# A change to a kernel

A Trainium2 kernel in raw Bass. Each change is traced through the code before it is run; then its result is given, and at the end why.

## The inputs

From the reference program:

~~~python
D_MODEL = 1024
BATCH = 1
SEQ = 512
DEPTH = 1
DEC_BATCH = 1
DEC_SEQ = 512
PAST_LEN = 128
GRID_W = 64
N_MIXERS = 3
EPS = 1e-6
NA_HEADS = 16
NA_HEAD_DIM = D_MODEL // NA_HEADS
NA_MAX_KH = 8
NA_KW = 16
POOL_WINDOWS = (2, 4, 8, 16)
POOL_GROUPS = 4
POOL_GROUP_DIM = D_MODEL // POOL_GROUPS
GLA_HEADS = 4
GLA_DK = D_MODEL // 2
GLA_DV = D_MODEL
GLA_HEAD_K = GLA_DK // GLA_HEADS
GLA_HEAD_V = GLA_DV // GLA_HEADS
GLA_GATE_RANK = 16
GLA_GATE_TAU = 16.0
GLA_CHUNK = 64
GLA_IN_WIDTH = 2 * GLA_DK + 2 * GLA_DV + 2 * GLA_GATE_RANK
N_EXPERTS = 16
EC_CAPACITY = 2
D_EXPERT = 2048
kernel_name = 'hybrid_bidir_encoder_na_pool_gla_ec'
_drawn_inputs = setup_inputs
def setup_inputs(seed: int = 0) -> dict:
    key = jax.random.key(seed)
    ks = jax.random.split(key, 24)
    n_a, n_b, n_c = _mixer_counts()
    nrm = jax.random.normal
    f32 = jnp.float32
    return {
        'x_prompt': nrm(ks[0], (BATCH, SEQ, D_MODEL), f32),
        'x_sample': nrm(ks[1], (DEC_BATCH, DEC_SEQ, D_MODEL), f32),
        'norm_mix_g': 1.0 + 0.02 * nrm(ks[2], (DEPTH, D_MODEL), f32),
        'norm_ffn_g': 1.0 + 0.02 * nrm(ks[3], (DEPTH, D_MODEL), f32),
        'final_norm_g': 1.0 + 0.02 * nrm(ks[4], (D_MODEL,), f32),
        'na_w_qkv': nrm(ks[5], (n_a, D_MODEL, 3 * D_MODEL), f32) * D_MODEL ** -0.5,
        'na_rpb': 0.02 * nrm(ks[6], (n_a, NA_HEADS, 2 * NA_MAX_KH - 1, 2 * NA_KW - 1), f32),
        'na_w_o': nrm(ks[7], (n_a, D_MODEL, D_MODEL), f32) * D_MODEL ** -0.5,
        'pool_w': nrm(ks[8], (n_b, POOL_GROUPS, POOL_GROUP_DIM, POOL_GROUP_DIM), f32) * POOL_GROUP_DIM ** -0.5,
        'pool_scale': 1.0 + 0.02 * nrm(ks[9], (n_b, D_MODEL), f32),
        'gla_w_in': nrm(ks[10], (n_c, D_MODEL, GLA_IN_WIDTH), f32) * D_MODEL ** -0.5,
        'gla_w_gate_f': nrm(ks[11], (n_c, GLA_GATE_RANK, GLA_DK), f32) * GLA_GATE_RANK ** -0.5,
        'gla_b_gate_f': 0.1 * nrm(ks[12], (n_c, GLA_DK), f32),
        'gla_w_gate_b': nrm(ks[13], (n_c, GLA_GATE_RANK, GLA_DK), f32) * GLA_GATE_RANK ** -0.5,
        'gla_b_gate_b': 0.1 * nrm(ks[14], (n_c, GLA_DK), f32),
        'gla_norm_g': 1.0 + 0.02 * nrm(ks[15], (n_c, GLA_DV), f32),
        'gla_w_o': nrm(ks[16], (n_c, GLA_DV, D_MODEL), f32) * GLA_DV ** -0.5,
        'router_w': nrm(ks[17], (DEPTH, D_MODEL, N_EXPERTS), f32) * D_MODEL ** -0.5,
        'moe_w_gate': nrm(ks[18], (DEPTH, N_EXPERTS, D_MODEL, D_EXPERT), f32) * D_MODEL ** -0.5,
        'moe_w_up': nrm(ks[19], (DEPTH, N_EXPERTS, D_MODEL, D_EXPERT), f32) * D_MODEL ** -0.5,
        'moe_w_down': nrm(ks[20], (DEPTH, N_EXPERTS, D_EXPERT, D_MODEL), f32) * D_EXPERT ** -0.5,
    }
def setup_inputs(seed=0):
    import zlib
    import numpy as np
    out = dict(_drawn_inputs(seed))
    spreads = {}
    factors = {'norm_mix_g': 5.91, 'norm_ffn_g': 3.479, 'final_norm_g': 2.87, 'na_rpb': 7.863}
    for name, (base, spread) in spreads.items():
        noise = np.random.default_rng([zlib.crc32(name.encode()), seed]).standard_normal(out[name].shape)
        drawn = base * np.exp(spread * noise) if base else spread * noise
        out[name] = __import__('jax').numpy.asarray(drawn.astype(out[name].dtype))
    for name, factor in factors.items():
        out[name] = (out[name] * factor).astype(out[name].dtype)
    return out
~~~

## The kernel

This version passes the check below. Parts that the changes do not touch are left out, as marked.

~~~python
import numpy as np
import concourse.bass as bass
from concourse import mybir
from contextlib import ExitStack
F32 = mybir.dt.float32
F32R = mybir.dt.float32r
U32 = mybir.dt.uint32
ALU = mybir.AluOpType
ACT = mybir.ActivationFunctionType
AX = mybir.AxisListType
P = 128
D = 1024
T = 512
TRUNKS = 2
GRID_W = 64
ROWS = T // GRID_W
# ... lines 17 to 19 left out
HD = D // HEADS
E = 16
# ... lines 22 to 26 left out
TILES = T // P
QCOLS = GRID_W // TILES
WIN = 2 * P
WIN_COL = [min(max(QCOLS * i - KW // 2, 0), GRID_W - WIN // ROWS) for i in range(TILES)]
KIND = [0, 1, 1, 2]
GROUP = 4
GROUPS = HEADS // GROUP
GC = GROUP * HD
RAW_SLOTS = 8
SLOTS = 4
PAIR = 2048
HALF = F // 2
BANK = 512
LINE = 512
FRONT_Q = TRUNKS * GROUPS
GU_PAIRS = 8
D_PAIRS = 4
OUT_JOBS = [(f"w{n}", b) for n, b in enumerate((0, 1, 5, 0, 1, 5, 0, 1))]
STAGES = {
    "pre": [("q0", 0), ("q1", 1), ("k0", 0), ("k1", 1)],
    "first": [("v0", 5), ("v1", 0), ("q0", 1), ("q1", 5), ("k0", 0), ("k1", 1), ("t0", 5), ("t1", 0)],
    "inner": [("v0", 1), ("v1", 5), *OUT_JOBS, ("q0", 5), ("q1", 0), ("k0", 1), ("t0", 5), ("t1", 0), ("k1", 1)],
    "last": [("v0", 1), ("v1", 5), *OUT_JOBS, ("t0", 5), ("t1", 0),
             *[(f"o{n}", b) for n, b in enumerate((1, 5, 0, 1, 5, 0, 1, 5))]],
}
PAIRS = [("q", 0), ("k", 0), ("v", 0), ("q", 1), ("k", 1), ("v", 1), ("w", 0), ("q", 2), ("k", 2), ("v", 2), ("w", 1),
# ... lines 53 to 59 stand in the diff
def stage_name(g):
    return {0: "first", GROUPS - 1: "last"}.get(g, "inner") if isinstance(g, int) else "inner"
def jobs_before(b, g, bank):
    pre, first, inner, last = (sum(k == bank for _, k in STAGES[n]) for n in ("pre", "first", "inner", "last"))
    at = b * (pre + first + (GROUPS - 2) * inner + last)
    if g is None:
        return at
    return at + pre + {"first": 0, "inner": first + (g - 1) * inner, "last": first + (GROUPS - 2) * inner}[stage_name(g)]
def turn(b, g, job):
    jobs = STAGES["pre" if g is None else stage_name(g)]
    at = [n for n, _ in jobs].index(job)
    bank = jobs[at][1]
# ... lines 72 to 80 stand in the diff
    wo_v = w_o.rearrange("(k p) n -> p k n", p=P)
    with ExitStack() as ctx:
        def sb(name, shape, dt=F32):
            return ctx.enter_context(nc.sbuf_tensor(name, shape, dt))
        def sem(name):
            return ctx.enter_context(nc.semaphore(name))
        ident = sb("ident", [P, P])
        rw = sb("rw", [P, KC, E])
        aff = sb("aff", [P, TILES, TRUNKS * E])
# ... lines 90 to 100 stand in the diff
        rinv = sb("rinv", [P, 2, TILES])
        lstat = sb("lstat", [P, TRUNKS, 3, TILES])
        topv = sb("topv", [TRUNKS * E, CAP])
        topi = sb("topi", [TRUNKS * E, CAP], U32)
        topt = sb("topt", [TRUNKS * E, 3, CAP], U32)
        gv = sb("gv", [TRUNKS * E, 2, CAP])
# ... lines 107 to 113 stand in the diff
            ut_high = front.enter_context(nc.sbuf_tensor("ut_high", [P, KC * T], F32R, align_bytes=LINE))
            ut_rest = front.enter_context(nc.sbuf_tensor("ut_rest", [P, KC * T], F32R, align_bytes=LINE))
        xt_high, xt_rest = sb_line("xt_high", [P, D], F32R), sb_line("xt_rest", [P, D], F32R)
        ht_high, ht_rest = sb_line("ht_high", [P, D], F32R), sb_line("ht_rest", [P, D], F32R)
        raw_more = sb_line("raw_more", [P, 2, PAIR])
        raw = sb_line("raw", [P, SLOTS, PAIR])
        w_high = sb_line("w_high", [P, SLOTS, PAIR], F32R)
        w_rest = sb_line("w_rest", [P, SLOTS, PAIR], F32R)
        xh = sb_line("xh", [P, TILES, D])
# ... lines 123 to 133 stand in the diff
        o = early[:, 6 * T:8 * T].rearrange("p (i n) -> p i n", i=TILES)
        scores = arena[:, 3, :].rearrange("p (i k) -> p i k", i=TILES)
        pt = arena[:, 2, :]
        rt = (v[:, :, :].rearrange("p i n -> p (i n)"), arena[:, 1, :])
        squares_junk = arena[:, 3, :]
        affw = v_off[0:TRUNKS * E, 0:2, :].rearrange("e a n -> e (a n)")
        xg = xh[:, 0, :]
        raws = [raw[:, j, :] for j in range(SLOTS)] + [raw_more[:, 0, :], raw_more[:, 1, :],
                                                       early[:, 0:PAIR], early[:, PAIR:2 * PAIR]]
# ... lines 143 to 152 stand in the diff
        const_in = sem("const_in")
        rw_in = sem("rw_in")
        bias_in = [sem(f"bias_in{s}") for s in range(2)]
        xe_in = [[sem(f"xe_in{b}{i}") for i in range(TILES)] for b in range(TRUNKS)]
        xh_in = sem("xh_in")
        grow_in = sem("grow_in")
        full = {k: sem(f"full{k}") for k in (0, 1, 5)}
        free = {k: sem(f"free{k}") for k in (0, 1, 5)}
        raw_in = [sem(f"raw_in{j}") for j in range(RAW_SLOTS)]
        voff_in = sem("voff_in")
        h_out = sem("h_out")
        u_out = sem("u_out")
        gathered = sem("gathered")
        scattered = sem("scattered")
        ys_free = sem("ys_free")
        h_in = [sem(f"h_in{c}") for c in range(TRUNKS)]
        y_out = sem("y_out")
        high_done = sem("high_done")
        rest_done = sem("rest_done")
        pair_used = sem("pair_used")
        zeros_done = sem("zeros_done")
        ssq_xa, ssq_xd = sem("ssq_xa"), sem("ssq_xd")
        ssq_f = sem("ssq_f")
        rstd_x = sem("rstd_x")
        rstd_f = sem("rstd_f")
        ssq_h = sem("ssq_h")
        rstd_done = sem("rstd_done")
        var_done = sem("var_done")
        sdev_done = sem("sdev_done")
# ... lines 182 to 204 left out
        aff_done = sem("aff_done")
        afft_mm = sem("afft_mm")
        top_step = sem("top_step")
        top_done = sem("top_done")
        route_mm = sem("route_mm")
        route_done = sem("route_done")
# ... lines 211 to 221 stand in the diff
        ys_done = sem("ys_done")
        fin_done = sem("fin_done")
        block = ctx.enter_context(nc.Block())
        def body_q(e, i):
            return FRONT_Q + GU_PAIRS // SLOTS + (2 * (GU_PAIRS + D_PAIRS) // SLOTS) * e + i // SLOTS
        def body_turn(e, i):
            return GU_PAIRS // RAW_SLOTS + (2 * (GU_PAIRS + D_PAIRS) // RAW_SLOTS) * e + i // RAW_SLOTS
        def pairs_before(e):
            return SLOTS * (body_q(e, 0) - FRONT_Q)
# ... lines 231 to 240 left out
        def _(sp):
            def load(q, j, src):
                if not (isinstance(q, int) and q == 0):
                    sp.wait_ge(rest_done, SLOTS * (q - 1) + j + 1)
                sp.dma_start(raw[:, j, :].rearrange("p (k n) -> p k n", k=src.shape[1]), src).then_inc(raw_in[j], 16)
# ... lines 246 to 250 left out
            def load_pair(e, i, src):
                sp.wait_ge(rest_done, SLOTS * (body_q(e, i) - RAW_SLOTS // SLOTS) + i % SLOTS + 1)
                r = i % RAW_SLOTS
                sp.dma_start(raws[r].rearrange("p (k n) -> p k n", k=src.shape[1]), src).then_inc(raw_in[r], 16)
            def load_first(i):
                if i < SLOTS:
                    return load(FRONT_Q, i, gate_up_rows(0, 0, i))
                if i < SLOTS + 2:
                    sp.wait_ge(voff_in, 32 * TRUNKS * GROUPS)
                elif i == SLOTS + 2:
                    sp.wait_ge(s_mm, HEADS * TRUNKS)
                else:
                    wait_full(sp, TRUNKS - 1, GROUPS - 1, "t1")
                src = gate_up_rows(0, 0, i)
                sp.dma_start(raws[i].rearrange("p (k n) -> p k n", k=src.shape[1]), src).then_inc(raw_in[i], 16)
            def load_nth(n):
# ... lines 267 to 269 left out
                if what == "w":
                    src = wo_v[:, 2 * g:2 * g + 2, :]
                else:
                    c = "qkv".index(what) * D + g * GC
                    src = wqkv_v[:, :, c:c + GC]
                load(n // SLOTS, n % SLOTS, src)
            def load_bias(A):
                if A >= TRUNKS * HEADS:
                    return
                if A >= 2:
                    sp.wait_ge(max_done, TILES * (A - 1))
                sp.dma_start(bias_sb[:, A % 2, :, :].rearrange("p a k -> p (a k)"),
                             bias[(A % HEADS) * P:(A % HEADS + 1) * P, :]).then_inc(bias_in[A % 2], 16)
            for i in range(TILES):
                sp.dma_start(early_t[:, i, :], x[i * P:(i + 1) * P, :]).then_inc(xe_in[0][i], 16)
            sp.dma_start(ident[:, :], identity).then_inc(const_in, 16)
            sp.dma_start(g_col[:, :], g_mix).then_inc(const_in, 16)
            for n in range(SLOTS):
                load_nth(n)
            sp.dma_start(gf_col[:, :], g_ffn_col).then_inc(rw_in, 16)
            sp.dma_start(rw[:, :, :], router_w.rearrange("(k p) e -> p k e", p=P)).then_inc(rw_in, 16)
            load_bias(0)
            load_bias(1)
            for n in range(SLOTS, 2 * SLOTS):
                load_nth(n)
            for b in range(TRUNKS):
                n = len(PAIRS) * b + 2 * SLOTS
# ... lines 297 to 306 left out
            def load_run(e, i, rows_of, of, h, count):
                for jj in range(count):
                    load_pair(e, i + jj, rows_of(of, h, jj))
            with sp.Fori(0, E - 1) as e:
                load_run(e, 0, gate_up_rows, e, 1, GU_PAIRS)
                load_run(e, GU_PAIRS, down_rows, e, 0, D_PAIRS)
                load_run(e, GU_PAIRS + D_PAIRS, gate_up_rows, e + 1, 0, GU_PAIRS)
                load_run(e, 2 * GU_PAIRS + D_PAIRS, down_rows, e, 1, D_PAIRS)
# ... lines 315 to 329 stand in the diff
                pool.dma_start(grow[:, :], g.broadcast_to([P, D])).then_inc(grow_in, 16)
            def rows_of(buf, dram, b, lo=0, hi=TILES):
                return buf[:, lo:hi, :], dram[b * T + lo * P:b * T + hi * P, :].rearrange("(i p) d -> p i d", p=P)
            pool.wait_ge(xe_in[0][TILES - 1], 16)
            pool.dma_start(*rows_of(xh, x, 0)).then_inc(xh_in, 16)
            load_grow(g_ffn)
            for b in range(TRUNKS):
# ... lines 337 to 339 left out
                if b:
                    pool.wait_ge(u_out, 32 * b)
                    pool.wait_ge(h_out, 16 * b)
                    pool.dma_start(*rows_of(xh, x, b)).then_inc(xh_in, 16)
                if b + 1 < TRUNKS:
                    pool.wait_ge(s_mm, HEADS * (b + 1))
                    for i in range(TILES):
                        if i == TILES - 1:
                            wait_full(pool, b, GROUPS - 1, "t1")
                        pool.dma_start(early_t[:, i, :], x[(b + 1) * T + i * P:(b + 1) * T + (i + 1) * P, :]).then_inc(xe_in[b + 1][i], 16)
                for k in full:
                    pool.wait_ge(free[k], jobs_before(b + 1, None, k))
                out, src = rows_of(xh, h_dram, b)
                pool.dma_start(src, out).then_inc(h_out, 16)
                pool.wait_ge(grow_in, 16)
                for i in range(TILES):
                    pool.wait_ge(scaled, TILES * b + i + 1)
                    nc.gpsimd.tensor_tensor(arena[:, i, :], arena[:, i, :], grow[:, :], ALU.mult).then_inc(xs_done, 1)
                    if i % 2:
                        pool.wait_ge(xs_done, TILES * b + i + 1)
                        out, src = rows_of(arena, u_dram, b, i - 1, i + 1)
                        pool.dma_start(src, out).then_inc(u_out, 16)
            load_grow(g_fin)
            def gather(e):
                pool.indirect_dma_start(xg, None, u_dram, bass.IndirectOffsetOnAxis(ap=rows[:, e:e + 1], axis=0)).then_inc(gathered, 16)
            pool.sem_inc(ys_free, 1)
            pool.wait_ge(u_out, 32 * TRUNKS)
# ... lines 367 to 373 stand in the diff
                    gather(e + 1)
                if e:
                    pool.wait_ge(scattered, 16 * e)
                    pool.sem_inc(ys_free, 1)
                pool.wait_ge(ys_done, e + 2)
# ... lines 379 to 388 stand in the diff
                act.wait_ge(raw_in[j], 16 * (q + 1))
                nc.scalar.copy(w_high[:, j, :], raw[:, j, :]).then_inc(high_done, 1)
            def square(c, src, i, junk, done):
                nc.scalar.activation(junk, src[:, i, :], ACT.Square, accum_out=ssq[:, TILES * c + i:TILES * c + i + 1]).then_inc(done, 1)
            def root(c):
                act.wait_ge(var_done, c + 1)
                nc.scalar.activation(sdev[:, TILES * c:TILES * (c + 1)], var[:, TILES * c:TILES * (c + 1)], ACT.Sqrt).then_inc(sdev_done, 1)
            def exponentials(A, hh):
                act.wait_ge(nmx_done, A + hh + 1)
                for i in range(TILES):
                    nc.scalar.activation(scores[:, i, :], scores[:, i, :], ACT.Exp, bias=nmx[:, hh % 2, i:i + 1],
                                         accum_out=psum_row[:, hh % 2, i:i + 1]).then_inc(exp_done, 1)
            def copy_pt(A, hh):
                act.wait_ge(pt_mm, A + hh + 1)
                nc.scalar.copy(pt[:, 512:1024], bank(3)).then_inc(pt_act, 1)
            def copy_v(b, g, part):
                k = wait_full(act, b, g, f"v{part}")
                nc.scalar.copy(v[:, 2 * part:2 * part + 2, :].rearrange("p i n -> p (i n)"), bank(k)).then_inc(free[k], 1)
            def shift_v(b, g):
                wait_copied(act, b, g, "v0")
                wait_copied(act, b, g, "v1")
                act.dma_start(v_off[0:HD, :, :], v[HD:P, 0:TILES - 1, :]).then_inc(voff_in, 16)
                act.dma_start(v_off[HD:P, :, :], v[0:HD, 1:TILES, :]).then_inc(voff_in, 16)
# ... lines 412 to 415 left out
            def split_ot(b, g):
                for f in range(2):
                    k = wait_full(act, b, g, f"t{f}")
                    nc.scalar.copy(ot_high[:, f, :], bank(k)).then_inc(oth_done, 1)
            def next_high(b, g, what, last_job, q):
                wait_full(act, b, g, last_job)
                high(q, SLOT["pre" if g is None else stage_name(g)][what])
# ... lines 423 to 427 left out
            def split_x(b):
                for kc in range(KC):
                    act.wait_ge(xt_front, KC * b + kc + 1)
                    nc.scalar.activation(ut_high[:, kc * T:(kc + 1) * T], bank(NORM_BANKS[kc % 4]), ACT.Copy,
                                         scale=g_col[:, kc:kc + 1]).then_inc(uth_done, 1)
# ... lines 433 to 436 left out
            def h_squares(b, i):
                wait_copied(act, b, GROUPS - 1, f"o{2 * i}")
                wait_copied(act, b, GROUPS - 1, f"o{2 * i + 1}")
                if i:
                    act.wait_ge(ssq_h, TILES * b + i)
                square(TRUNKS + b, xh, i, squares_junk, ssq_h)
            def copy_h(b, i):
                act.wait_ge(rt_mm, TILES * b + i + 1)
                nc.scalar.copy(rt[i % 2][:, 0:BANK], bank(ROUTER_BANKS[i % 2])).then_inc(rt_act, 1)
            def scale_h(b):
                act.wait_ge(rstd_done, b + 1)
                act.wait_ge(rt_used, TILES * (b + 1))
                for i in range(TILES):
                    at = TILES * (TRUNKS + b) + i
                    nc.scalar.activation(arena[:, i, :], xh[:, i, :], ACT.Copy, scale=rstd[:, at:at + 1]).then_inc(scaled, 1)
# ... lines 452 to 519 left out
            def step_silu(s, used_by_gate_up):
                act.wait_ge(pair_used, used_by_gate_up)
                nc.scalar.activation(silu, bank(0, 2), ACT.Silu).then_inc(silu_done, 1)
            def rows_high(e):
                act.wait_ge(xt_mm, e + 1)
                nc.scalar.copy(xt_high[:, :], bank(6, 2)).then_inc(xth_done, 1)
            def hidden_high(s):
                act.wait_ge(ht_mm, s + 1)
                nc.scalar.copy(ht_high[:, :], bank(6, 2)).then_inc(hth_done, 1)
            def result(e, used_by_down):
                act.wait_ge(pair_used, used_by_down)
                act.wait_ge(ys_free, e + 1)
                nc.scalar.activation(ys, bank(4, 2), ACT.Copy, scale=gate_w[:, bass.ds(e, 1)]).then_inc(ys_done, 1)
            def highs(e, lo, hi):
                for i in range(lo, hi):
                    q, before = (FRONT_Q + i // SLOTS, 0) if e is None else (body_q(e, i), body_turn(e, i))
                    act.wait_ge(pair_used, SLOTS * (q - FRONT_Q - 1) + i % SLOTS + 1)
                    act.wait_ge(raw_in[i % RAW_SLOTS], 16 * ((FRONT_Q if i % RAW_SLOTS < SLOTS else 0) + before + 1))
                    nc.scalar.copy(w_high[:, i % SLOTS, :], raws[i % RAW_SLOTS]).then_inc(high_done, 1)
            rows_high(0)
            highs(None, SLOTS, GU_PAIRS)
            highs(0, 0, AHEAD)
            step_silu(0, GU_PAIRS)
            highs(0, AHEAD, HT_AFTER)
            hidden_high(0)
            with act.Fori(0, E - 1) as e:
                highs(e, HT_AFTER, 12)
                step_silu(2 * e + 1, pairs_before(e) + GU_PAIRS)
                rows_high(e + 1)
                highs(e, 12, 12 + HT_AFTER)
# ... lines 550 to 594 stand in the diff
                nc.vector.reciprocal(newt[:, 0, cols], sdev[:, cols]).then_inc(norm_step, 1)
                dve.wait_ge(norm_step, n + 1)
                nc.vector.tensor_tensor(newt[:, 1, cols], newt[:, 0, cols], newt[:, 0, cols], ALU.mult).then_inc(norm_step, 1)
                dve.wait_ge(norm_step, n + 2)
                nc.vector.tensor_tensor(newt[:, 2, cols], newt[:, 1, cols], var[:, cols], ALU.mult).then_inc(norm_step, 1)
# ... lines 600 to 606 stand in the diff
                nc.vector.scalar_tensor_tensor(out=dst[:, i, :], in0=src[:, i, :], scalar=rstd[:, TILES * c + i:TILES * c + i + 1],
                                               in1=grow[:, :], op0=ALU.mult, op1=ALU.mult).then_inc(done, 1)
            def biased(A, b, g, hh):
                dve.wait_ge(s_mm, A + hh + 1)
                dve.wait_ge(bias_in[hh % 2], 16 * (HEADS // 2 * b + GROUP // 2 * g + hh // 2 + 1))
                nc.vector.memset(nmx[:, hh % 2, :], 0.0)
                for i in range(TILES):
                    nc.vector.tensor_tensor_reduce(out=scores[:, i, :], in0=ps[:, 6 * BANK + i * WIN:6 * BANK + (i + 1) * WIN],
                                                   in1=bias_sb[:, hh % 2, KIND[i], :], scale=1.0, scalar=-3e38, op0=ALU.add,
                                                   op1=ALU.max, accum_out=mx[:, hh % 2, i:i + 1]).then_inc(max_done, 1)
                dve.wait_ge(max_done, TILES * (A + hh + 1))
                nc.vector.tensor_scalar(nmx[:, hh % 2, :], mx[:, hh % 2, :], -1.0, None, ALU.mult).then_inc(nmx_done, 1)
# ... lines 619 to 621 left out
            def output(A, hh):
# ... lines 623 to 626 left out
                nc.vector.tensor_tensor(o[:, :, hh * HD:(hh + 1) * HD],
                                        bank(4)[:, 0:TILES * HD].rearrange("p (i n) -> p i n", i=TILES),
                                        rinv[:, s, :].rearrange("p (i a) -> p i a", a=1).broadcast_to([P, TILES, HD]), ALU.mult).then_inc(o_done, 1)
# ... lines 630 to 632 left out
            def split_ot(b, g):
                for f in range(2):
                    k, _ = turn(b, g, f"t{f}")
                    dve.wait_ge(oth_done, 2 * (GROUPS * b + g) + f + 1)
                    nc.vector.tensor_tensor(ot_rest[:, f, :], bank(k), ot_high[:, f, :].bitcast(F32), ALU.subtract).then_inc(free[k], 1)
            def add_out(b, g, what, lo, hi):
                for n in range(lo, hi):
                    k = wait_full(dve, b, g, f"{what}{n}")
                    part = xh[:, n // 2, (n % 2) * BANK:(n % 2 + 1) * BANK]
                    nc.vector.tensor_tensor(part, bank(k), part, ALU.add).then_inc(free[k], 1)
            def x_squares(b, i):
# ... lines 644 to 647 left out
                nc.vector.tensor_tensor_reduce(out=arena[:, 2, :], in0=early_t[:, i, :], in1=early_t[:, i, :], scale=1.0,
                                               scalar=0.0, op0=ALU.mult, op1=ALU.add, accum_out=ssq[:, at:at + 1]).then_inc(ssq_xd, 1)
            def x_scale(b):
                for i in range(TILES):
                    nc.vector.tensor_scalar(early_t[:, i, :], early_t[:, i, :], rstd[:, TILES * b + i:TILES * b + i + 1], None,
                                            ALU.mult).then_inc(xe_done, 1)
            def copy_h(b, i):
                dve.wait_ge(rt_mm, TILES * b + i + 1)
                nc.vector.tensor_copy(rt[i % 2][:, BANK:2 * BANK], bank(ROUTER_BANKS[i % 2] + 1)).then_inc(rt_dve, 1)
            def split_x(b):
                for kc in range(KC):
                    dve.wait_ge(uth_done, KC * b + kc + 1)
                    nc.vector.scalar_tensor_tensor(out=ut_rest[:, kc * T:(kc + 1) * T], in0=bank(NORM_BANKS[kc % 4]),
                                                   scalar=g_col[:, kc:kc + 1], in1=ut_high[:, kc * T:(kc + 1) * T].bitcast(F32),
                                                   op0=ALU.mult, op1=ALU.subtract).then_inc(utr_done, 1)
# ... lines 663 to 734 left out
            nc.vector.tensor_tensor(rw[:, :, :], rw[:, :, :], gf_col[:, :].rearrange("p (k a) -> p k a", a=1).broadcast_to([P, KC, E]),
                                    ALU.mult).then_inc(rw_done, 1)
# ... lines 737 to 739 left out
            for b in range(TRUNKS):
                dve.wait_ge(xh_in, 16 * (b + 1))
                if b:
                    dve.wait_ge(u_out, 32 * b)
# ... lines 744 to 758 left out
                nc.vector.tensor_tensor(lg[:, :, :], logits, spread(rstd[:, TILES * (TRUNKS + b):TILES * (TRUNKS + b + 1)]), ALU.mult).then_inc(lg_step, 1)
# ... lines 760 to 762 left out
                nc.vector.tensor_tensor(lg[:, :, :], lg[:, :, :], spread(lstat[:, b, 0, :]), ALU.subtract).then_inc(lg_step, 1)
                dve.wait_ge(lexp_done, b + 1)
                nc.vector.tensor_reduce(lstat[:, b, 1, :], lg[:, :, :], AX.X, ALU.add).then_inc(aff_done, 1)
# ... lines 766 to 768 left out
                nc.vector.tensor_tensor(aff[:, :, b * E:(b + 1) * E], lg[:, :, :], spread(lstat[:, b, 2, :]), ALU.mult).then_inc(aff_done, 1)
# ... lines 770 to 797 left out
            nc.vector.tensor_scalar(rows[CAP:P, :], bank(1)[CAP:P, 3 * E:4 * E], float(T), None, ALU.add).then_inc(route_done, 1)
            def step_hidden(s):
                dve.wait_ge(silu_done, s + 1)
                nc.vector.tensor_tensor(hid, bank(2, 2), silu, ALU.mult).then_inc(hid_done, 1)
            def rows_rest(e):
                dve.wait_ge(xth_done, e + 1)
                nc.vector.tensor_tensor(xt_rest[:, :], bank(6, 2), xt_high[:, :].bitcast(F32), ALU.subtract).then_inc(xtr_done, 1)
            def hidden_rest(s):
                dve.wait_ge(hth_done, s + 1)
                nc.vector.tensor_tensor(ht_rest[:, :], bank(6, 2), ht_high[:, :].bitcast(F32), ALU.subtract).then_inc(htr_done, 1)
            def rests(e, lo, hi):
                for i in range(lo, hi):
                    rest(FRONT_Q + i // SLOTS if e is None else body_q(e, i), i % SLOTS, i % RAW_SLOTS)
            rest(FRONT_Q, SLOT["last"]["o"])
            rows_rest(0)
            rests(None, SLOTS, GU_PAIRS)
            rests(0, 0, AHEAD)
            step_hidden(0)
            with dve.Fori(0, E - 1) as e:
                rests(e, AHEAD, HT_AFTER)
                hidden_rest(2 * e)
                rests(e, HT_AFTER, 12)
                step_hidden(2 * e + 1)
                rows_rest(e + 1)
                rests(e, 12, 12 + HT_AFTER)
                hidden_rest(2 * e + 1)
                rests(e, 12 + HT_AFTER, 24)
                step_hidden(2 * e + 2)
                rests(e + 1, 0, AHEAD)
            rests(E - 1, AHEAD, HT_AFTER)
            hidden_rest(2 * E - 2)
            rests(E - 1, HT_AFTER, 12)
            step_hidden(2 * E - 1)
# ... lines 831 to 856 stand in the diff
                for part in range(3):
                    for out, lh, lr, rh, rr, start, stop in terms:
                        lhs, rhs = ((lh, rh), (lh, rr), (lr, rh))[part]
                        done = nc.tensor.matmul(out, lhs, rhs, start=start and part == 0, stop=stop and part == 2)
                return done
            def w(j, lo, n):
# ... lines 863 to 868 left out
            def pair_ready(n):
                pe.wait_ge(rest_done, n + 1)
            def project_t(b, g, job, n):
# ... lines 872 to 875 left out
                for kc in range(KC):
                    if g is None and job == "q0":
                        pe.wait_ge(utr_done, KC * b + kc + 1)
                    at = slice(kc * T, (kc + 1) * T)
                    last = products([(bank(k), *w(SLOT["pre" if g is None else stage_name(g)][job[0]], kc * GC + m * P, P),
# ... lines 881 to 915 left out
            def values(A, b, g, hh):
# ... lines 917 to 924 left out
                for i in range(TILES):
                    row = WIN_COL[i] * ROWS
# ... lines 927 to 1057 left out
            def gate_up(s, q_of):
                for i in range(GU_PAIRS):
                    j = i % SLOTS
                    pe.wait_ge(rest_done, SLOTS * q_of(i) + j + 1)
# ... lines 1062 to 1066 left out
                    last.then_inc(pair_used, 1)
            def down(s, h, q_of, lo, first=0, end=D_PAIRS, lhs=(ht_high, ht_rest)):
                pe.wait_ge(htr_done, s + 1)
                for i in range(lo + first, lo + end):
                    j = i % SLOTS
                    pe.wait_ge(rest_done, SLOTS * q_of(i) + j + 1)
# ... lines 1073 to 1077 left out
                    last.then_inc(pair_used, 1)
            def hidden_t(s):
                pe.wait_ge(hid_done, s + 1)
                for c in range(HALF // P):
                    last = nc.tensor.transpose(bank(6, 2)[:, c * P:(c + 1) * P], hid[:, c * P:(c + 1) * P], ident[:, :])
                last.then_inc(ht_mm, 1)
            rows_t(0, None)
            pe.wait_ge(xtr_done, 1)
            gate_up(0, lambda i: FRONT_Q + i // SLOTS)
            hidden_t(0)
            with pe.Fori(0, E - 1) as e:
                at = lambda s: lambda i: body_q(e, s + i)
# ... lines 1090 to 1096 left out
                down(2 * e + 1, 1, at(0), 20)
                hidden_t(2 * e + 2)
            at = lambda s: lambda i: body_q(E - 1, s + i)
            gate_up(2 * E - 1, at(0))
            pe.wait_ge(ys_done, E)
            down(2 * E - 2, 0, at(0), 8, 0, 2)
# ... lines 1103 to 1118 stand in the diff
    for i in (0, 1, 3):
        qc, kcol = QCOLS * i + q // ROWS, WIN_COL[i] + k // ROWS
        start = np.clip(qc - KW // 2, 0, GRID_W - KW)
        inside = (kcol[None] >= start[:, None]) & (kcol[None] < start[:, None] + KW)
        dr = (k % ROWS)[None] - (q % ROWS)[:, None] + KH - 1
        dc = np.where(inside, kcol[None] - qc[:, None] + KW - 1, 0)
        out.append(np.where(inside[None], rpb[:, dr, dc], np.float32(MASKED)))
    return np.ascontiguousarray(np.stack(out, 2).reshape(HEADS * P, 3 * WIN))
def kernel(x_prompt, x_sample, norm_mix_g, norm_ffn_g, final_norm_g, na_w_qkv, na_rpb, na_w_o, pool_w, pool_scale,
           gla_w_in, gla_w_gate_f, gla_b_gate_f, gla_w_gate_b, gla_b_gate_b, gla_norm_g, gla_w_o,
           router_w, moe_w_gate, moe_w_up, moe_w_down):
    import concourse.bacc as bacc
    from concourse.bass_utils import run_bass_kernel_spmd
    by_column = lambda a: np.asarray(a).reshape(ROWS, GRID_W, D).transpose(1, 0, 2).reshape(T, D)
    by_row = lambda a: np.ascontiguousarray(a.reshape(GRID_W, ROWS, D).transpose(1, 0, 2).reshape(1, T, D))
    arrays = {
        "x": np.concatenate([by_column(x_prompt), by_column(x_sample)]),
        "g_mix": np.ascontiguousarray(np.asarray(norm_mix_g).reshape(KC, P).T),
        "g_ffn_col": np.ascontiguousarray(np.asarray(norm_ffn_g).reshape(KC, P).T),
        "g_ffn": np.asarray(norm_ffn_g).reshape(1, D),
        "g_fin": np.asarray(final_norm_g).reshape(1, D),
        "w_qkv": np.asarray(na_w_qkv)[0],
        "bias": bias_layout(np.asarray(na_rpb)[0]),
        "w_o": np.asarray(na_w_o)[0],
        "router_w": np.asarray(router_w)[0],
        "w_gate": np.asarray(moe_w_gate).reshape(E * D, F),
# ... lines 1145 to 1151 stand in the diff
    y = nc.dram_tensor("y", (TRUNKS * T, D), F32, kind="ExternalOutput").ap()
    encoder_kernel(nc, *[args[n] for n in arrays], y)
    got = run_bass_kernel_spmd(nc, [arrays], core_ids=[0]).results[0]["y"]
    return by_row(got[:T]), by_row(got[T:])
~~~

## The check

Each version is built for the chip and then run in the instruction-level simulator with its race detector on. The run must end, and the outputs must be finite and agree with the reference within bounds. A version can fail by a data race, a semaphore race, a deadlock, NaN or inf, wrong values, a read of memory that it has not written, or a refusal by the build. The simulator fills memory that was never written with NaN and refuses most reads of bytes that still belong to an earlier tile.

## Change 1, to the kernel above

~~~diff
--- before.py
+++ after.py
@@ -53,7 +53,6 @@
          ("q", 3), ("k", 3), ("v", 3), ("w", 2), ("w", 3)]
 SLOT = {"pre": dict(q=0, k=1), "first": dict(v=2, q=3, k=0), "inner": dict(v=1, w=2, q=3, k=0), "last": dict(v=1, w=2, o=3)}
 FRONT_PAIRS = TRUNKS * len(PAIRS)
-ADD_BANKS = (0, 2, 6)
 ROUTER_BANKS = (2, 6)
 NORM_BANKS = (2, 3, 6, 7)
 K_BANK = 1
@@ -72,9 +71,10 @@
     return bank, jobs_before(b, g, bank) + sum(k == bank for _, k in jobs[:at])
 AHEAD = 3
 FIN_POOL = (2, 3)
+FIN_SQUARE = 6
 FIN_VECTOR = tuple(t for t in range(TRUNKS * TILES) if t not in FIN_POOL)
 HT_AFTER = 6
-def encoder_kernel(nc, x, g_mix, g_ffn_col, g_ffn, g_fin, w_qkv, bias, w_o, router_w, w_gate, w_up, w_down, identity, token_numbers, y):
+def encoder_kernel(nc, x, g_mix, g_ffn_col, g_ffn, g_fin, w_qkv, bias, w_o, router_w, w_gate, w_up, w_down, identity, y):
     h_dram = nc.dram_tensor("h_rows", [TRUNKS * T, D], F32).ap()
     u_dram = nc.dram_tensor("u_rows", [TRUNKS * T, D], F32).ap()
     wqkv_v = w_qkv.rearrange("(k p) n -> p k n", p=P)
@@ -90,11 +90,11 @@
         lg = sb("lg", [P, TILES, E])
         g_col = sb("g_col", [P, KC])
         gf_col = sb("gf_col", [P, KC])
-        ssq = sb("ssq", [P, 24])
-        var = sb("var", [P, 24])
-        sdev = sb("sdev", [P, 24])
-        rstd = sb("rstd", [P, 24])
-        newt = sb("newt", [P, 3, 24])
+        ssq = sb("ssq", [P, 28])
+        var = sb("var", [P, 28])
+        sdev = sb("sdev", [P, 28])
+        rstd = sb("rstd", [P, 28])
+        newt = sb("newt", [P, 3, 28])
         mx = sb("mx", [P, 2, TILES])
         nmx = sb("nmx", [P, 2, TILES])
         psum_row = sb("psum_row", [P, 2, TILES])
@@ -107,7 +107,6 @@
         gi = sb("gi", [TRUNKS * E, 2, CAP])
         gate_w = sb("gate_w", [P, E])
         rows = sb("rows", [P, E], U32)
-        last_row = sb("last_row", [P, 1])
         def sb_line(name, shape, dt=F32):
             return ctx.enter_context(nc.sbuf_tensor(name, shape, dt, align_bytes=LINE))
         with ExitStack() as front:
@@ -123,11 +122,13 @@
         arena = sb_line("arena", [P, TILES, D])
         early = sb_line("early", [P, TILES * D])
         v = sb_line("v", [P, TILES, GC])
-        v_off = sb_line("v_off", [P, TILES - 1, GC])
-        bias_sb = sb_line("bias_sb", [P, 2, 3, WIN])
-        ot_high = sb_line("ot_high", [P, 2, T], F32R)
-        ot_rest = sb_line("ot_rest", [P, 2, T], F32R)
         grow = sb_line("grow", [P, D])
+        with ExitStack() as attention:
+            v_off = attention.enter_context(nc.sbuf_tensor("v_off", [P, TILES - 1, GC], F32, align_bytes=LINE))
+            bias_sb = attention.enter_context(nc.sbuf_tensor("bias_sb", [P, 2, 3, WIN], F32, align_bytes=LINE))
+            ot_high = attention.enter_context(nc.sbuf_tensor("ot_high", [P, 2, T], F32R, align_bytes=LINE))
+            ot_rest = attention.enter_context(nc.sbuf_tensor("ot_rest", [P, 2, T], F32R, align_bytes=LINE))
+        h_more = sb_line("h_more", [P, TILES, D])
         early_t = early[:, :].rearrange("p (i d) -> p i d", i=TILES)
         qz = early[:, 0:4 * T].rearrange("p (a m t) -> p a m t", a=2, m=2)
         kt = early[:, 4 * T:6 * T].rearrange("p (m t) -> p m t", m=2)
@@ -143,10 +144,8 @@
         silu = xh[:, 1, :]
         hid = xh[:, 2, :]
         ys = xh[:, 3, :]
-        numbers = v[:, :, :].rearrange("p i n -> p (i n)")
-        one_hot = ot_high[:, :, :].rearrange("p f t -> p (f t)")
-        ys_high, ys_rest = ht_high, ht_rest
-        h_rows = (arena, raw[:, 0:2, :].rearrange("p j (i d) -> p (j i) d", i=2))
+        h_rows = (arena, h_more)
+        last_h = v[:, :, :].rearrange("p i n -> p (i n)")
         ps = ctx.enter_context(nc.psum_tensor("ps", [P, 8 * BANK], F32))
         def bank(b, n=1):
             return ps[:, b * BANK:(b + n) * BANK]
@@ -211,11 +210,11 @@
         xt_mm, xth_done, xtr_done = sem("xt_mm"), sem("xth_done"), sem("xtr_done")
         silu_done, hid_done = sem("silu_done"), sem("hid_done")
         ht_mm, hth_done, htr_done = sem("ht_mm"), sem("hth_done"), sem("htr_done")
-        numbers_in = sem("numbers_in")
-        last_row_done = sem("last_row_done")
-        one_hot_done = sem("one_hot_done")
-        ysh_done, ysr_done = sem("ysh_done"), sem("ysr_done")
-        add_mm = sem("add_mm")
+        last_in = sem("last_in")
+        y_pool = sem("y_pool")
+        ssq_fd, ssq_l = sem("ssq_fd"), sem("ssq_l")
+        rstd_l = sem("rstd_l")
+        last_done = sem("last_done")
         h_done = sem("h_done")
         fin_scaled = sem("fin_scaled")
         fin_pool = sem("fin_pool")
@@ -315,15 +314,10 @@
             load_run(E - 1, 0, gate_up_rows, E - 1, 1, GU_PAIRS)
             load_run(E - 1, GU_PAIRS, down_rows, E - 1, 0, D_PAIRS)
             load_run(E - 1, GU_PAIRS + D_PAIRS, down_rows, E - 1, 1, D_PAIRS)
-            sp.wait_ge(scattered, 16 * (E - 1))
-            sp.wait_ge(u_out, 32 * TRUNKS)
-            sp.wait_ge(rest_done, SLOTS * body_q(E - 1, RAW_SLOTS + 1) + 2)
-            for c in range(TRUNKS):
-                sp.dma_start(h_rows[c][:, :, :], h_dram[c * T:(c + 1) * T, :].rearrange("(i p) d -> p i d", p=P)).then_inc(h_in[c], 16)
             for n, t in enumerate(FIN_VECTOR):
                 sp.wait_ge(fin_done, n + 1)
                 sp.dma_start(y[t * P:(t + 1) * P, :], h_rows[t // TILES][:, t % TILES, :]).then_inc(y_out, 16)
-            sp.wait_ge(y_out, 16 * TRUNKS * TILES)
+            sp.wait_ge(y_out, 16 * len(FIN_VECTOR))
         @block.gpsimd
         def _(pool):
             def load_grow(g):
@@ -367,7 +361,6 @@
             pool.wait_ge(h_out, 16 * TRUNKS)
             pool.wait_ge(route_done, 1)
             gather(0)
-            pool.dma_start(numbers, token_numbers.broadcast_to([P, TRUNKS * T])).then_inc(numbers_in, 16)
             for e in range(E - 1):
                 if e + 1 < E:
                     pool.wait_ge(xt_mm, e + 1)
@@ -379,10 +372,23 @@
                 pool.indirect_dma_start(h_dram, bass.IndirectOffsetOnAxis(ap=rows[:, e:e + 1], axis=0), ys, None,
                                         compute_op=ALU.add).then_inc(scattered, 16)
             pool.wait_ge(scattered, 16 * (E - 1))
+            last_rows = bass.IndirectOffsetOnAxis(ap=rows[:, E - 1:E], axis=0)
+            for c in range(TRUNKS):
+                out, src = rows_of(h_rows[c], h_dram, c)
+                pool.dma_start(out, src).then_inc(h_in[c], 16)
+            pool.indirect_dma_start(last_h, None, h_dram, last_rows).then_inc(last_in, 16)
+            pool.wait_ge(grow_in, 16 * 2)
             for n, t in enumerate(FIN_POOL):
                 pool.wait_ge(fin_scaled, n + 1)
                 row = h_rows[t // TILES][:, t % TILES, :]
                 nc.gpsimd.tensor_tensor(row, row, grow[:, :], ALU.mult).then_inc(fin_pool, 1)
+                pool.wait_ge(fin_pool, n + 1)
+                pool.dma_start(y[t * P:(t + 1) * P, :], row).then_inc(y_pool, 16)
+            pool.wait_ge(y_pool, 16 * len(FIN_POOL))
+            pool.wait_ge(y_out, 16 * len(FIN_VECTOR))
+            pool.wait_ge(last_done, 1)
+            pool.indirect_dma_start(y, last_rows, last_h, None).then_inc(y_pool, 16)
+            pool.wait_ge(y_pool, 16 * (len(FIN_POOL) + 1))
         @block.scalar
         def _(act):
             def high(q, j):
@@ -550,45 +556,63 @@
                 hidden_high(2 * e + 1)
                 highs(e, 12 + HT_AFTER, 24)
                 step_silu(2 * e + 2, pairs_before(e) + 2 * GU_PAIRS + D_PAIRS)
-                highs(e + 1, 0, HT_AFTER)
+                highs(e + 1, 0, D_PAIRS)
+                result(e, pairs_before(e) + 2 * (GU_PAIRS + D_PAIRS))
+                highs(e + 1, D_PAIRS, HT_AFTER)
                 hidden_high(2 * e + 2)
-                result(e, pairs_before(e) + 2 * (GU_PAIRS + D_PAIRS))
             highs(E - 1, HT_AFTER, 12)
             step_silu(2 * E - 1, pairs_before(E - 1) + GU_PAIRS)
-            highs(E - 1, 12, 14)
-            act.wait_ge(ht_mm, 2 * E)
-            nc.scalar.copy(xt_high[:, :], bank(6, 2)).then_inc(hth_done, 1)
-            highs(E - 1, 14, 16)
-            act.wait_ge(pair_used, pairs_before(E - 1) + GU_PAIRS + 2 * D_PAIRS)
-            nc.scalar.activation(ys_high[:, :], bank(4, 2), ACT.Copy, scale=gate_w[:, E - 1:E]).then_inc(ysh_done, 1)
-            for c in range(TRUNKS):
-                for i in range(TILES):
-                    t = TILES * c + i
-                    act.wait_ge(h_done, t + 1)
-                    if t >= 2:
-                        act.wait_ge(ssq_f, t - 1)
-                    square(4 + c, h_rows[c], i, xh[:, t % 2, :], ssq_f)
-                root(4 + c)
-            for n, t in enumerate(FIN_POOL):
+            def h_square(t):
+                c, i = t // TILES, t % TILES
+                n = t - (t > FIN_SQUARE)
+                act.wait_ge(h_in[c], 16)
+                if n >= 2:
+                    act.wait_ge(ssq_f, n - 1)
+                square(4 + c, h_rows[c], i, (xg, ys)[n % 2], ssq_f)
+            def scale(n, t):
                 c, i = t // TILES, t % TILES
                 act.wait_ge(rstd_f, c + 1)
                 nc.scalar.activation(h_rows[c][:, i, :], h_rows[c][:, i, :], ACT.Copy,
                                      scale=rstd[:, TILES * (4 + c) + i:TILES * (4 + c) + i + 1]).then_inc(fin_scaled, 1)
+            highs(E - 1, 12, 13)
+            h_square(0)
+            highs(E - 1, 13, 14)
+            h_square(1)
+            act.wait_ge(ht_mm, 2 * E)
+            nc.scalar.copy(xt_high[:, :], bank(6, 2)).then_inc(hth_done, 1)
+            h_square(2)
+            highs(E - 1, 14, 15)
+            h_square(3)
+            highs(E - 1, 15, 16)
+            root(4)
+            h_square(4)
             for n, t in enumerate(FIN_POOL):
-                act.wait_ge(fin_pool, n + 1)
-                act.dma_start(y[t * P:(t + 1) * P, :], h_rows[t // TILES][:, t % TILES, :]).then_inc(y_out, 16)
+                scale(n, t)
+            h_square(5)
+            h_square(7)
+            root(5)
+            act.wait_ge(h_done, 1)
+            act.wait_ge(ssq_f, TRUNKS * TILES - 1)
+            nc.scalar.activation(xg, last_h, ACT.Square, accum_out=ssq[:, 24:25]).then_inc(ssq_l, 1)
+            root(6)
         @block.vector
         def _(dve):
             def rest(q, j, r=None):
                 dve.wait_ge(high_done, SLOTS * q + j + 1)
                 nc.vector.tensor_tensor(w_rest[:, j, :], raws[j if r is None else r], w_high[:, j, :].bitcast(F32), ALU.subtract).then_inc(rest_done, 1)
             def one_over_rms(c):
-                cols = slice(TILES * c, TILES * (c + 1))
+                cols = slice(TILES * c, TILES * (c + 1) if c < 3 * TRUNKS else TILES * c + 1)
                 if c < TRUNKS:
                     dve.wait_ge(ssq_xa, 2 * (c + 1))
                     dve.wait_ge(ssq_xd, 2 * (c + 1))
+                elif c < 2 * TRUNKS:
+                    dve.wait_ge(ssq_h, TILES * (c % TRUNKS + 1))
+                elif c < 3 * TRUNKS:
+                    dve.wait_ge(ssq_f, TILES * (c % TRUNKS + 1) - (c % TRUNKS))
+                    if c % TRUNKS:
+                        dve.wait_ge(ssq_fd, 1)
                 else:
-                    dve.wait_ge(ssq_h if c < 2 * TRUNKS else ssq_f, TILES * (c % TRUNKS + 1))
+                    dve.wait_ge(ssq_l, 1)
                 nc.vector.tensor_scalar(var[:, cols], ssq[:, cols], 1.0 / D, EPS, ALU.mult, ALU.add).then_inc(var_done, 1)
                 dve.wait_ge(sdev_done, c + 1)
                 n = 4 * c
@@ -600,7 +624,7 @@
                 dve.wait_ge(norm_step, n + 3)
                 nc.vector.tensor_scalar(newt[:, 1, cols], newt[:, 2, cols], -0.5, 1.5, ALU.mult, ALU.add).then_inc(norm_step, 1)
                 dve.wait_ge(norm_step, n + 4)
-                done = (rstd_x, rstd_done, rstd_f)[c // TRUNKS]
+                done = (rstd_x, rstd_done, rstd_f, rstd_l)[c // TRUNKS]
                 nc.vector.tensor_tensor(rstd[:, cols], newt[:, 0, cols], newt[:, 1, cols], ALU.mult).then_inc(done, 1)
                 dve.wait_ge(done, c % TRUNKS + 1)
             def normalise(c, dst, src, i, done):
@@ -831,26 +855,31 @@
             rests(E - 1, 12, 14)
             dve.wait_ge(hth_done, 2 * E)
             nc.vector.tensor_tensor(xt_rest[:, :], bank(6, 2), xt_high[:, :].bitcast(F32), ALU.subtract).then_inc(htr_done, 1)
-            rests(E - 1, 14, 16)
-            dve.wait_ge(numbers_in, 16)
-            nc.vector.tensor_copy(last_row[:, :], rows[:, E - 1:E]).then_inc(last_row_done, 1)
-            dve.wait_ge(last_row_done, 1)
-            nc.vector.tensor_scalar(one_hot, numbers, last_row[:, 0:1], None, ALU.is_equal).then_inc(one_hot_done, 1)
-            dve.wait_ge(ysh_done, 1)
-            nc.vector.scalar_tensor_tensor(out=ys_rest[:, :], in0=bank(4, 2), scalar=gate_w[:, E - 1:E], in1=ys_high[:, :].bitcast(F32),
-                                           op0=ALU.mult, op1=ALU.subtract).then_inc(ysr_done, 1)
-            for t in range(TRUNKS * TILES):
-                row = h_rows[t // TILES][:, t % TILES, :]
-                if t % TILES == 0:
-                    dve.wait_ge(h_in[t // TILES], 16)
-                dve.wait_ge(add_mm, t + 1)
-                nc.vector.tensor_tensor(row, bank(ADD_BANKS[t % 3], 2), row, ALU.add).then_inc(h_done, 1)
+            rests(E - 1, 14, 15)
+            one_over_rms(4)
+            rests(E - 1, 15, 16)
             dve.wait_ge(grow_in, 16 * 2)
-            for c in range(TRUNKS):
-                one_over_rms(4 + c)
-                for i in range(TILES):
-                    if TILES * c + i in FIN_VECTOR:
-                        normalise(4 + c, h_rows[c], h_rows[c], i, fin_done)
+            def finish(t):
+                normalise(4 + t // TILES, h_rows[t // TILES], h_rows[t // TILES], t % TILES, fin_done)
+            finish(0)
+            finish(1)
+            dve.wait_ge(h_in[1], 16)
+            at = TILES * 4 + FIN_SQUARE
+            part = h_rows[1][:, FIN_SQUARE % TILES, :]
+            nc.vector.tensor_tensor_reduce(out=hid, in0=part, in1=part, scale=1.0, scalar=0.0, op0=ALU.mult, op1=ALU.add,
+                                           accum_out=ssq[:, at:at + 1]).then_inc(ssq_fd, 1)
+            dve.wait_ge(last_in, 16)
+            dve.wait_ge(pair_used, pairs_before(E - 1) + GU_PAIRS + 2 * D_PAIRS)
+            nc.vector.scalar_tensor_tensor(out=last_h, in0=bank(4, 2), scalar=gate_w[:, E - 1:E], in1=last_h,
+                                           op0=ALU.mult, op1=ALU.add).then_inc(h_done, 1)
+            one_over_rms(5)
+            finish(4)
+            one_over_rms(6)
+            finish(5)
+            finish(6)
+            finish(7)
+            nc.vector.scalar_tensor_tensor(out=last_h, in0=last_h, scalar=rstd[:, 24:25], in1=grow[:, :],
+                                           op0=ALU.mult, op1=ALU.mult).then_inc(last_done, 1)
         @block.tensor
         def _(pe):
             def products(terms):
@@ -1103,16 +1132,6 @@
             hidden_t(2 * E - 1)
             down(2 * E - 2, 0, at(0), 8, 2, 4)
             down(2 * E - 1, 1, at(0), 12, lhs=(xt_high, xt_rest))
-            pe.wait_ge(one_hot_done, 1)
-            pe.wait_ge(ysr_done, 1)
-            for t in range(TRUNKS * TILES):
-                if t >= 3:
-                    pe.wait_ge(h_done, t - 2)
-                for part in (ys_high, ys_rest):
-                    for n in range(2):
-                        last = nc.tensor.matmul(bank(ADD_BANKS[t % 3] + n), one_hot[:, t * P:(t + 1) * P], part[:, n * BANK:(n + 1) * BANK],
-                                                start=part is ys_high, stop=part is ys_rest)
-                last.then_inc(add_mm, 1)
 def bias_layout(rpb):
     q, k = np.arange(P), np.arange(WIN)
     out = []
@@ -1145,7 +1164,6 @@
         "w_up": np.asarray(moe_w_up).reshape(E * D, F),
         "w_down": np.asarray(moe_w_down).reshape(E * F, D),
         "identity": np.eye(P, dtype=np.float32),
-        "token_numbers": np.arange(TRUNKS * T, dtype=np.float32).reshape(1, TRUNKS * T),
     }
     nc = bacc.Bacc("TRN2", target_bir_lowering=False, num_devices=1)
     args = {n: nc.dram_tensor(n, a.shape, mybir.dt.from_np(a.dtype), kind="ExternalInput").ap() for n, a in arrays.items()}
~~~

### Trace

1. Hunks in the diff's order.
 - `ADD_BANKS` goes, `FIN_SQUARE = 6` comes, and the `token_numbers` argument goes.
 - `ssq`, `var`, `sdev`, `rstd` and `newt` grow from 24 to 28 columns; `last_row` goes.
 - `v_off`, `bias_sb`, `ot_high` and `ot_rest` move into a closed stack, and `h_more` is allocated after it.
 - `h_rows` becomes `(arena, h_more)`; `last_h` is a view of `v`.
 - Semaphores: `last_in`, `y_pool`, `ssq_fd`, `ssq_l`, `rstd_l` and `last_done` come; the one-hot ones go.
 - SP loses the `h_dram` reload and its three waits.
 - Pool gains the reload, a gather into `last_h`, two `y` stores and a last indirect store to `y`.
 - ACT: `result(e)` moves earlier; the tail is rewritten with `h_square`, `scale`, `root(4..6)`.
 - DVE: `one_over_rms` gets a case c = 6; the tail is rewritten.
 - PE loses the one-hot matmuls, and the host loses its array.

2. Space and overlay. Freed per partition: `v_off` 3·256·4 = 3072, `bias_sb` 2·3·256·4 = 6144, `ot_high` and `ot_rest` 4096 each, 17408 B in all. `h_more` takes 4·1024·4 = 16384 B and fits there. Do old readers end before it is written? Pool writes it after `pool.wait_ge(scattered, 16 * (E - 1))`, having earlier waited `route_done` (after `affw`, in `v_off`) and `h_out` and `u_out` for both trunks, which follow attention and its output projection. Closed.

3. The dropped SP waits. `u_out` is kept by Pool's own `pool.wait_ge(u_out, 32 * TRUNKS)`. The `rest_done` wait protected `raw[:, 0:2]`, which is no longer a destination. `scattered` is waited by Pool before the reload. The accumulate into `h_dram` has therefore landed before both reads of it; the Trainium skill's DMA page asks for exactly that full-count wait.

4. `result(e)` moved. With `body_q(e, 0) - FRONT_Q` = 2 + 6e, `pairs_before(e)` = 8 + 24e. `highs(e + 1, 0, D_PAIRS)` waits `pair_used` for 24e+29 to 24e+32; `result(e)` waits 24e+32, already met by the fourth high. `ys_free` ≥ e+1 needs scatter e−1 and `xt_mm` ≥ e+1, and `rows_high(e + 1)` has already waited `xt_mm` ≥ e+2. `highs(e + 1, 4, 6)` wait 24e+33 and 24e+34, the first two pairs of the next `gate_up`. PE reaches them after `hidden_t(2 * e + 2)`, fed by a silu issued earlier on ACT. Trips 0, 7 and 14 give the same relation. No cycle.

5. ACT tail junk buffers. `h_square(t)` uses n = t for 0..5 and n = 6 for t = 7, alternating `xg` and `ys`. `xg` was last read by `rows_t(15)`, and `rows_high(15)` waited `xt_mm` 16. `ys` was last read by scatter 14, which Pool awaited before the DMA that raises `h_in`. Reuse: n = 2 waits `ssq_f` 1, n = 6 waits 5, so the n−2 square has completed. The last square into `xg` waits `ssq_f` ≥ 7, and seven squares increment it. Closed.

6. Could ACT and DVE wait on each other? DVE runs `rests(E - 1, 14, 15)`, then `one_over_rms(4)`, then `rests(E - 1, 15, 16)`. ACT runs high 15 before `root(4)`. High 15 waits `pair_used` 4·94+4 = 380, which is 368+8+4, the last pair of `down(2E-2)`; that pair does not use rest 15. Then `var_done` 5 releases `root(4)`, `sdev_done` 5 releases DVE, and rest 15 follows. `down(2E-1)` ends at 384, equal to `pairs_before(15) + GU_PAIRS + 2 * D_PAIRS`. Closed without a cycle.

7. Squares against counts. c = 4 waits `ssq_f` 4 (tiles 0..3). c = 5 waits 4·2−1 = 7, plus `ssq_fd` 1 for tile 6. Tile 6 writes `hid`, whose reader `hidden_t(2E-1)` is behind `ht_mm` 32 and then `hth_done` 32, which DVE waited. In-place finishes follow these waits; `fin_done` order is 0, 1, 4, 5, 6, 7, equal to `FIN_VECTOR`.

8. The last row group. `scalar_tensor_tensor` takes one PSUM tensor, `bank(4, 2)`, and `last_h` from SBUF, which is legal for VectorE. `h_done` 1 releases ACT's square into `ssq[:, 24:25]`, and `ssq_l` 1 releases `one_over_rms(6)`.

9. Columns in c = 6. DVE uses `cols = slice(TILES * c, ... else TILES * c + 1)` = 24:25. It writes `var[:, 24:25]` only and then waits `sdev_done` ≥ 7. ACT's `root(6)` is the unchanged function: `sdev[:, TILES * c:TILES * (c + 1)], var[:, TILES * c:TILES * (c + 1)]`, which is columns 24:28 of both. Who writes `var[:, 25:28]` before that? The printed writer of `var` is the `tensor_scalar` in `one_over_rms`: c = 0..5 cover columns 0..23 and c = 6 covers 24. Columns 25, 26 and 27 are new with this change. `var` is allocated from the outer context among the first tensors, so it is not an overlay of something written earlier.

10. Could an unprinted fill cover them? The printed code shows no memset of `var`. Before the change all 24 columns were written by six calls of four columns, so none was needed. Narrowing DVE's slice to one column fits that: `ssq[:, 25:28]` has no writer either. The narrowing was not applied in `root`. So `root(6)` takes the square root of three columns holding the simulator's NaN fill, on every schedule.

11. Does that NaN reach `y`? `reciprocal(newt[:, 0, cols], sdev[:, cols])` uses column 24 only, and `rstd[:, 24:25]` scales `last_h`. Columns 25..27 of `sdev` are never used, so the arithmetic of `y` stays correct; the fault is the read itself.

12. Remaining places. `y_pool` is waited at 32, the sum of two stores, then 48; `y_out` is waited at 96, the sum of six. The indirect store to `y` comes after both and after `last_done`, so the overwritten rows are ordered. `norm_step` for c = 6 starts at 24 = 4·6, and `rstd_l` is index 3 of the tuple. Row indices are distinct: each trunk's top tokens, with the second half offset by `T`. These close.

13. Weighing. Ordering, counts, space and the final scatter hold up. The one fault is step 9's read of `var[:, 25:28]`, certain and late, met before `one_over_rms(6)` can finish. The forecast is a refused read of never-written memory; the nearest alternative is the same event reported as a NaN on the way.

Verdict before the run: it reads memory that it has not written, or goes out of bounds (chance of passing: 7 in 100).

### Result

The version read memory that it had not written, or went out of bounds.

~~~text
RuntimeError: Attempt to read data for sbuf tensor var (id: 13) accessed memory that's partially uninitialized
~~~

## Trying a fix

Step 9 found this fault: the message's `var` is read by `root(6)` over columns 24:28, while `one_over_rms(6)` wrote only 24:25, hence "partially uninitialized". The repair must give `root` the same column bound; filling unused columns would only hide the mismatch.

~~~diff
--- before.py
+++ after.py
@@ -399,5 +399,6 @@
             def root(c):
                 act.wait_ge(var_done, c + 1)
-                nc.scalar.activation(sdev[:, TILES * c:TILES * (c + 1)], var[:, TILES * c:TILES * (c + 1)], ACT.Sqrt).then_inc(sdev_done, 1)
+                cols = slice(TILES * c, TILES * (c + 1) if c < 3 * TRUNKS else TILES * c + 1)
+                nc.scalar.activation(sdev[:, cols], var[:, cols], ACT.Sqrt).then_inc(sdev_done, 1)
             def exponentials(A, hh):
                 act.wait_ge(nmx_done, A + hh + 1)
~~~

For c = 6 both engines now touch column 24 only, and calls 0 to 5 keep their four columns. `var_done` and `sdev_done` still rise once per call, and no space is added. The remaining risk is a fault hidden behind the refused read, in the last `scalar_tensor_tensor` or the indirect store to `y`. The printed waits order both, so a pass is likely. Chance of passing: 88 in 100.

The patched version passed the check.

The pass confirms that the refused read is gone and that the feared hidden fault did not appear in the simulator; the patched version was not run on a chip. The patch cures the fault: `root` no longer touches the columns without a writer, and calls 0 to 5 do as before. It adds no wait and gives up no overlap and no part of the change. The printed code shows no other place to mend.

## Why change 1 failed

The rule that a read of never-written memory is refused comes from the check. Before change 1 the same `root` line was protected by its partner: `one_over_rms` wrote all four columns in each of six calls, which was the whole width.

A chip would not give a wrong `y` from this, since the printed code uses none of the extra columns. Only the checker objects; the chip was not run.

The trace in hindsight. The forecast of the trace was right. Steps 9 and 10 decided it, by comparing the slices of the two engines and counting the columns without a writer. The message settles step 10's doubt about an unprinted fill and step 13's alternative of a NaN on the way. Recounted and right: 17408 B against 16384, `pair_used` 24e+32, 380 and 384, `ssq_f` 7, `y_out` 96, `norm_step` 24. The PE order in step 4, the last `rows_t` read in step 5 and the distinct rows in step 12 rest partly on left-out lines; the pass of the patched version bears on them in the simulator only.

To carry over. When a change narrows the columns that one engine writes for a new case of a shared helper, check the partner helper on the other engine that reads the same tensor by its own slice, above all when the tensor was widened in the same change.
